# A change to a kernel

A Trainium2 kernel in Tile for eight cores. Each change is traced through the code before it is run; then its result is given, and at the end why.

## The inputs

From the reference program:

~~~python
D_MODEL = 1024
BATCH = 1
SEQ = 512
DEPTH = 2
MIX_WIDTH = D_MODEL
SSM_WIDTH = MIX_WIDTH // 2
POOL_WIDTH = MIX_WIDTH - SSM_WIDTH
SSM_GROUP = 16
SSM_GROUPS = SSM_WIDTH // SSM_GROUP
SSM_STATE = 64
POOL_WINDOWS = (2, 4, 8, 16)
POOL_GROUPS = 4
POOL_GROUP_WIDTH = POOL_WIDTH // POOL_GROUPS
PEER_HEADS = 8
PEER_N_KEYS = 128
PEER_N_EXPERTS = PEER_N_KEYS * PEER_N_KEYS
PEER_KEY_DIM = 256
PEER_HALF = PEER_KEY_DIM // 2
PEER_TOPK = 16
PEER_CHUNK = 128
RMS_EPS = 1e-6
DT_MIN = 1e-3
DT_MAX = 1e-1
kernel_name = 'hybrid_s5_pool_peer'
~~~

The reference program's inputs, by name, type and shape, before any split over the cores:

~~~text
x: bfloat16 [1, 512, 1024]
norm_mix: bfloat16 [2, 1024]
w_in: bfloat16 [2, 1024, 1024]
a_re: bfloat16 [2, 32, 64]
a_im: bfloat16 [2, 32, 64]
log_dt: bfloat16 [2, 32]
b_re: bfloat16 [2, 32, 64, 16]
b_im: bfloat16 [2, 32, 64, 16]
c_re: bfloat16 [2, 32, 16, 64]
c_im: bfloat16 [2, 32, 16, 64]
d_skip: bfloat16 [2, 32, 16]
w_glu: bfloat16 [2, 512, 512]
b_glu: bfloat16 [2, 512]
w_pool: bfloat16 [2, 4, 128, 128]
pool_scale: bfloat16 [2, 512]
g_out_ssm: bfloat16 [2, 512]
g_out_pool: bfloat16 [2, 512]
w_out: bfloat16 [2, 1024, 1024]
norm_ffn: bfloat16 [2, 1024]
w_q: bfloat16 [2, 1024, 2048]
k1: bfloat16 [2, 128, 128]
k2: bfloat16 [2, 128, 128]
u_experts: bfloat16 [2, 16384, 1024]
v_experts: bfloat16 [2, 16384, 1024]
norm_final: bfloat16 [1024]
~~~

## The kernel

This version passes the check below. Parts that the changes do not touch are left out, as marked.

~~~python
import numpy as np
import ml_dtypes
import concourse.bass as bass
import concourse.tile as tile
from concourse import mybir
from concourse.kernels.custom_comms.mesh import (
    tile_mesh_allgather_device,
    tile_mesh_alltoall_device,
)
ALL8 = ("core_a", "core_b", "hbm")
GROUPS = [list(range(8))]
FP = mybir.dt.float32
BF = mybir.dt.bfloat16
U32 = mybir.dt.uint32
I32 = mybir.dt.int32
ACT = mybir.ActivationFunctionType
ALU = mybir.AluOpType
AX = mybir.AxisListType
L = 2
TWO_PI = 6.283185307179586
MAGIC = 12582912.0
BIG = 1.0e6
PARTS = ((0, 48), (48, 64))
# ... lines 24 to 39 left out
def _bf(a):
    return np.asarray(a, dtype=np.float32).astype(ml_dtypes.bfloat16)
def _consts():
    pm = np.zeros((8, 128, 2, 144), np.float32)
    for core in range(8):
        win = (2, 4, 8, 16)[core // 2]
        for first in range(2):
            for tp in range(128):
                for t in range(tp, min(144, tp + win)):
                    cnt = min(t + 1, win) if first == 0 else win
                    pm[core, tp, first, t] = 1.0 / cnt
                pm[core, tp, first, tp] -= 1.0
# ... lines 52 to 54 left out
    cf["jv"] = np.tile(jv[None, :], (128, 1))
# ... lines 56 to 62 left out
    cb["ones"] = np.ones((128, 128))
    cb["halves"] = (k[:, None] // 64 == k[None, :] // 64) * np.where(k < 64, 0.25, 1.0)[:, None]
    vk = (k // 4) % 4
    cb["neg"] = -BIG * (k[:, None] // 4 == k[None, :] // 4).astype(np.float32)
    cb["iota"] = np.tile(k[None, :], (128, 1))
# ... lines 68 to 72 left out
def bc(ap, axis, n):
    a = ap.unsqueeze(axis)
    s = list(a.shape)
    s[axis] = n
    return a.to_broadcast(s)
def kernel(tc: tile.TileContext, ins: dict, outs: list) -> None:
    nc = tc.nc
    V, S, G, T = nc.vector, nc.scalar, nc.gpsimd, nc.tensor
    out = outs[0]
    pm, cf, cb = _consts()
    def cat(d):
        off, parts, o = {}, [], 0
        for n, a in d.items():
            off[n] = (o, o + a.shape[1])
            parts.append(a)
            o += a.shape[1]
        return off, np.concatenate(parts, axis=1)
# ... lines 90 to 95 left out
    ET = mybir.EngineType
    ORDERED = {ET.PE, ET.Activation, ET.DVE, ET.Pool, ET.SP}
    import contextlib
    with contextlib.ExitStack() as st:
        cp = st.enter_context(tc.tile_pool(name="cp", bufs=1))
        sp = st.enter_context(tc.tile_pool(name="sp", bufs=2))
        wp = st.enter_context(tc.tile_pool(name="wp", bufs=1))
        pp = st.enter_context(tc.tile_pool(name="pp", bufs=1, space=bass.MemoryType.PSUM))
        st.enter_context(tc.manual_schedule(engines=ORDERED))
        def ps_mm(name="mm", dt=FP, shape=(128, 512)):
            return pp.tile(list(shape), dt, name=name, tag="mm", bufs=2)
        def ps_um(name="um", dt=FP, shape=(128, 512)):
            return pp.tile(list(shape), dt, name=name, tag="um", bufs=3)
        def ps_tp(shape, dt=BF):
            return pp.tile(list(shape), dt, name="tp", tag="tp", bufs=1)
        def ps_sm(shape, dt=FP):
            return pp.tile(list(shape), dt, name="sm", tag="sm", bufs=2)
        bt = cp.tile([128, barr.shape[1]], BF, name="bt")
        nc.sync.dma_start(out=bt[:, 0:128], in_=b_d[:, 0:128])
        xin = sp.tile([64, 1024], BF, name="xin", tag="sB", bufs=1)
        nc.sync.dma_start(out=xin[:], in_=ins["x"][0, :, :])
        rowe = cp.tile([28, 128], BF, name="rowe")
# ... lines 118 to 124 left out
        ft = cp.tile([128, farr.shape[1]], FP, name="ft")
        nc.sync.dma_start(out=ft[:], in_=f_d[:, :])
        bnat = cp.tile([128, 2, 4, 16], BF, name="bnat")
        for ri, n in enumerate(("b_re", "b_im")):
            nc.gpsimd.dma_start(out=bnat[:, ri], in_=ins[n][:, :, :, :].rearrange("l (gp gl) p h -> (gl p) (l gp) h", gl=2))
        cnat = cp.tile([64, 2, 2, 64], BF, name="cnat")
        for ri, n in enumerate(("c_re", "c_im")):
            nc.gpsimd.dma_start(out=cnat[:, ri], in_=ins[n][:, :, :, :].rearrange("l g h p -> (g h) l p"))
        scrt = wp.tile([128, 8192], BF, name="scr0", tag="gr")
        rowl = cp.tile([58, 128], BF, name="rowl")
        V.memset(rowl[:], 0.0)
        CLs = [cp.tile([128, 2, 2, 8, 64], BF, name="CL", tag="CL%d" % l) for l in range(L)]
        C0s = [cp.tile([128, 2, 2, 64], BF, name="C0", tag="C0%d" % l) for l in range(L)]
# ... lines 138 to 141 left out
        def load_late():
            q2 = nc.sync
            q2.dma_start(out=rowl[56:58, 0:64], in_=ins["d_skip"][:, :, :].rearrange("l g h -> l (g h)"))
            q2.dma_start(out=rowl[56:58, 64:128], in_=ins["pool_scale"][:, :])
            q2.dma_start(out=rowl[0:16, :], in_=ins["norm_ffn"][:, :].rearrange("l (t p) -> (l t) p", p=128))
            q2.dma_start(out=rowl[16:24, :], in_=ins["norm_final"][:].rearrange("(t p) -> t p", p=128))
            q2.dma_start(out=rowl[24:40, 0:64], in_=ins["g_out_ssm"][:, :].rearrange("l (s p) -> (l s) p", p=64))
            q2.dma_start(out=rowl[24:40, 64:128], in_=ins["g_out_pool"][:, :].rearrange("l (s p) -> (l s) p", p=64))
            q2.dma_start(out=rowl[40:56, 0:64], in_=ins["b_glu"][:, :].rearrange("l (s p) -> (l s) p", p=64))
        def cF(n):
            return ft[:, foff[n][0]:foff[n][1]]
        def cB(n):
            return bt[:, boff[n][0]:boff[n][1]]
        ident, ones = cB("ident"), cB("ones")
        eps = cp.tile([128, 1], FP, name="eps")
        V.memset(eps[:], 1e-6)
        def load_win(l, gate=None):
            w = wp.tile([128, 8, 256], BF, name="win", tag="win")
            if gate is not None:
                G.tensor_copy(w[:, 0, 0:1], gate)
            src = ins["w_in"][l, :, :].rearrange("(t p) m -> p t m", p=128)
            nc.sync.dma_start(out=w[:, :, 0:64], in_=src[:, :, bass.ds(pid * 64, 64)])
            nc.sync.dma_start(out=w[:, :, 128:256], in_=src[:, :, bass.ds(512 + (pid // 2) * 128, 128)])
            wpl = wp.tile([128, 128], BF, name="wpl", tag="wpl")
            V.memset(wpl[:, 0:64], 0.0)
            nc.sync.dma_start(out=wpl[:, 64:128], in_=ins["w_pool"][l, 0, :, :])
            kn = wp.tile([128, 2, 128], BF, name="kn", tag="kn")
            nc.sync.dma_start(out=kn[:, 0], in_=ins["k1"][l, :, :])
            nc.sync.dma_start(out=kn[:, 1], in_=ins["k2"][l, :, :])
            return w, wpl, kn
        def twice(w):
            S.copy(w[:, :, 64:128], w[:, :, 0:64])
        def load_wg(l, gate=None):
            wg = wp.tile([64, 8, 512], BF, name="wg", tag="ag")
            if gate is not None:
                G.tensor_copy(wg[:, 0, 0:1], gate[0:64, 0:1])
            nc.sync.dma_start(out=wg[:], in_=ins["w_glu"][l, :, :].rearrange("(s p) m -> p s m", p=64))
            return wg
        def load_wo(l, halves=(0, 1), wo=None):
            if wo is None:
                wo = wp.tile([128, 8, 1024], BF, name="wo", tag="gs")
            for h in halves:
                nc.sync.dma_start(out=wo[64 * h:64 * h + 64],
                                  in_=ins["w_out"][l, 512 * h:512 * h + 512, :].rearrange("(s p) m -> p s m", p=64))
            return wo
        def hold(eng, dst, gate):
            if eng is S:
                S.copy(dst, gate)
            else:
                eng.tensor_copy(dst, gate)
        def load_wq(l, c, gate=None, eng=None):
            src = ins["w_q"][l, :, :].rearrange("(t p) m -> p t m", p=128)
            w = wp.tile([128, 8, 512], BF, name="wq", tag="vt", bufs=4)
            if gate is not None:
                hold(eng or G, w[:, 0, 0:1], gate)
            nc.sync.dma_start(out=w[:], in_=src[:, :, 512 * c:512 * c + 512])
            return w
        def load_v(l, c):
            src = ins["v_experts"][l, :, :].rearrange("(a p) d -> p a d", p=128)
            v = wp.tile([128, 16, 256], BF, name="vt", tag="vt", bufs=4)
            nc.sync.dma_start(out=v[:], in_=src[:, :, 256 * c:256 * c + 256])
            return v
        class UT:
            def __init__(self, l):
                self.src = ins["u_experts"][l, :, :].rearrange("(a p) d -> p a d", p=128)
                self.un, self.loaded, self.done, self.back = {}, 0, 0, []
                self.ut = None
            def load(self, gate=None, eng=None):
                e = self.loaded
                un = sp.tile([128, 2, 1024], BF, name="un", tag="un", bufs=2)
                if gate is not None:
                    hold(eng or G, un[:, 0, 0:1], gate[0:128, 0:1])
                nc.sync.dma_start(out=un[:], in_=self.src[:, e:e + 2])
                for i in range(2):
                    self.un[e + i] = un[:, i]
                self.loaded += 2
            def load4(self, gate=None, eng=None):
                e = self.loaded
                un = wp.tile([128, 4, 1024], BF, name="un4", tag="vt", bufs=4)
                if gate is not None:
                    hold(eng or G, un[:, 0, 0:1], gate[0:128, 0:1])
                nc.sync.dma_start(out=un[:], in_=self.src[:, e:e + 4])
                for i in range(4):
                    self.un[e + i] = un[:, i]
                self.loaded += 4
            def flush(self):
                for e, pt, eng in self.back:
                    if eng == "V":
                        V.tensor_copy(self.ut[:, :, e, :], pt[:])
                    else:
                        S.copy(self.ut[:, :, e, :], pt[:])
                self.back = []
            def turn(self, n, engs="S"):
                self.flush()
                for i in range(min(n, 2)):
                    e = self.done
                    if e >= 16 or e not in self.un:
                        return
                    if self.ut is None:
                        self.ut = wp.tile([128, 8, 16, 128], BF, name="ut", tag="ut")
                    pt = ps_um("pt", BF, (128, 8, 128))
                    for dt in range(8):
                        T.transpose(pt[:, dt], self.un[e][:, 128 * dt:128 * dt + 128], ident)
                    self.back.append((e, pt, engs[i % len(engs)]))
                    self.done += 1
            def fill(self, engs):
                for eng in engs:
                    self.turn(1, eng)
                    self.flush()
        prm = cp.tile([128, 86], FP, name="prm")
        prt = ps_sm([128, 28], BF)
        T.transpose(prt[:], rowe[:], ident[0:28, 0:28])
        xps = ps_tp([128, 8, 64])
        for dt in range(8):
            T.transpose(xps[:, dt], xin[:, 128 * dt:128 * dt + 128], ident[0:64, 0:64])
        V.tensor_copy(prm[:, 82:86], prt[:, 24:28])
        V.tensor_copy(prm[:, 72:80], prt[:, 16:24])
        V.tensor_copy(prm[:, 0:16], prt[:, 0:16])
        lre, lim, ldt = prm[:, 72:76], prm[:, 76:80], prm[:, 82:86]
        dtt = cp.tile([128, 4], FP, name="dtt")
        S.activation(dtt[:], ldt, ACT.Exp)
        lr = cp.tile([128, 4], FP, name="lr")
        th = cp.tile([128, 4], FP, name="th")
# ... lines 265 to 267 left out
        def halves_of(n):
            return [slice(0, n // 2), slice(n // 2, n)]
        def inv_root(ss, n):
            rows, cols = ss.shape
            k = 0.375 * 0.375
            r = sp.tile([128, 64], FP, name="rstd", tag="rstd")[0:rows, 0:cols]
            V.tensor_scalar(r, ss, 1.0 / (n * k), 1e-6 / k, ALU.mult, ALU.add)
            yi = sp.tile([128, 64], I32, name="yi", tag="y0")[0:rows, 0:cols]
            V.tensor_scalar(yi, r.bitcast(I32), -0.5, float(0x5F3759DF), ALU.mult, ALU.add)
            y = yi.bitcast(FP)
            u = sp.tile([128, 64], FP, name="nta", tag="nta")[0:rows, 0:cols]
# ... lines 279 to 283 left out
        def warm(func):
            d = sp.tile([128, 1], FP, name="warm", tag="warm")
            S.activation(d[:], eps[:], func)
        def rms_T(src, gcol, n, lhs, dst, between=lambda: None):
            cols = src.shape[2]
            sq = sp.tile([128, 8, 64], BF, name="sq", tag="sq", bufs=1)[:, :, 0:cols]
            ss = ps_sm([128, cols])
            for hs in halves_of(8):
                S.activation(sq[:, hs], src[:, hs], ACT.Square)
                for i in range(hs.start, hs.stop):
                    T.matmul(ss[:], lhs, sq[:, i], start=(i == 0), stop=(i == 7))
            sg = sp.tile([128, 8, 64], FP, name="sg", tag="sA", bufs=1)[:, :, 0:cols]
            V.tensor_tensor(sg, src, bc(gcol, 2, cols), op=ALU.mult)
            between()
            y = inv_root(ss[:], n)
            for hs in halves_of(8):
                V.tensor_tensor(dst[:, hs], sg[:, hs], bc(y, 1, 4), op=ALU.mult)
            return y
        class Mix:
            def __init__(self, l):
                self.l, self.w = l, None
                self.hall = wp.tile([128, 4096], BF, name="hall", tag="hall")
                self.rall = sp.tile([128, 512], FP, name="rall", tag="rall", bufs=1)
                self.ups = self.plp = self.u2 = None
            def part(self, p):
                a, b = PARTS[p]
                return (self.hall[:, 64 * a:64 * b].rearrange("p (r d t) -> p r d t", r=8, d=8),
                        self.rall[:, 8 * a:8 * b].rearrange("p (r t) -> p r t", r=8))
            def start(self, p, x, between=lambda: None, after=lambda: None):
# ... lines 313 to 317 left out
                xc = sp.tile([128, (512, 128)[p]], BF, name="xc", tag=("hn", "xc1")[p], bufs=1)[:, 0:8 * n]
                V.tensor_tensor(xc.rearrange("p (d t) -> p d t", d=8), xh, bc(prm[:, 8 * l:8 * l + 8], 2, n), op=ALU.mult)
                sq = sp.tile([128, 8, 64], BF, name="sqx", tag="sq", bufs=1)[:, :, a:b]
                S.activation(sq, xh, ACT.Square)
# ... lines 322 to 336 left out
            def both(self, x):
                l = self.l
                sq = sp.tile([128, 8, 64], BF, name="sqx", tag="sq", bufs=1)
                S.activation(sq[:], x, ACT.Square)
                xcs = []
                for p, (a, b) in enumerate(PARTS):
                    n = b - a
                    xc = sp.tile([128, (512, 128)[p]], BF, name="xc", tag=("hn", "xc1")[p], bufs=1)[:, 0:8 * n]
                    V.tensor_tensor(xc.rearrange("p (d t) -> p d t", d=8), x[:, :, a:b],
                                    bc(prm[:, 8 * l:8 * l + 8], 2, n), op=ALU.mult)
                    xcs.append(xc)
                ss = ps_sm([128, 64])
                for i in range(8):
                    T.matmul(ss[:], ones, sq[:, i], start=(i == 0), stop=(i == 7))
                def send():
# ... lines 352 to 354 left out
                    with tc.collective(replica_groups=GROUPS, shared_outs=hs + rs, sems=4) as cc:
                        pat = "R p f -> S p R f"
                        todo = [(d, m) for d, m in zip(hs, xcs)]
                        todo += [(d, y[:, a:b]) for d, (a, b) in zip(rs, PARTS)]
                        inc = [cc.remote_dma_broadcast_einops(d, m, remote_sem=sem, repeat=pat)
                               for (d, m), sem in zip(todo, cc.sems)]
                        for (d, _), sem, i in zip(todo, cc.sems, inc):
                            cc.wait_inc(sem, i, acquire=[d])
                    return y
                return send
            def project(self, p, mid=lambda: None, which=(0, 1)):
                if self.ups is None:
                    self.ups, self.plp = ps_mm("ups"), ps_mm("plp")
                hp, rp = self.part(p)
                a, b = PARTS[p]
                for i in which:
                    if i:
                        mid()
                    d = (self.ups, self.plp)[i][:].rearrange("p (s t) -> p s t", s=8)[:, :, a:b]
                    for dt in range(8):
                        T.matmul(d, self.w[:, dt, 128 * i:128 * i + 128], hp[:, :, dt],
                                 start=(dt == 0), stop=(dt == 7))
            def scale(self, p, which=(0, 1)):
                if self.u2 is None:
                    self.u2 = sp.tile([128, 513], BF, name="u2", tag="u2", bufs=1)
                    self.upT = sp.tile([128, 512], BF, name="upT", tag="upT", bufs=1)
# ... lines 381 to 392 left out
        NJ = 80
        w_next = load_win(0)
        utl = UT(0)
        utl.load()
        load_late()
        pmt = cp.tile([128, 288], BF, name="pmt")
# ... lines 399 to 403 left out
        mag = cp.tile([128, 4, 16], FP, name="mag")
        V.tensor_tensor(mag[:], bc(lr[:], 2, 16), bc(jv[:, 0:16], 1, 4), op=ALU.mult)
        S.activation(mag[:], mag[:], ACT.Exp)
        ang = cp.tile([128, 2, 4, NJ], FP, name="ang")
        rnd = scrt[:, 2048:3328].bitcast(FP).rearrange("p (a b c) -> p a b c", a=2, b=4)
        def angles(js, gs_, rnd_=None, V=V):
            nj, ng = js.stop - js.start, gs_.stop - gs_.start
            rn = rnd[:, :, gs_, js] if rnd_ is None else rnd_
            an = ang[:, :, gs_, js]
            V.tensor_tensor(an[:, 1], bc(th[:, gs_], 2, nj), bc(jv[:, js], 1, ng), op=ALU.mult)
            V.tensor_scalar(an[:, 0], an[:, 1], 0.25, None, ALU.add)
            V.tensor_scalar(rn, an, MAGIC, None, ALU.add)
            V.tensor_scalar(rn, rn, MAGIC, None, ALU.subtract)
            V.tensor_tensor(an, an, rn, op=ALU.subtract)
            return lambda: S.activation(an, an, ACT.Sin, scale=TWO_PI * (1 - 1e-7))
        sines = angles(slice(0, 16), slice(0, 4))
        sines2 = angles(slice(16, NJ), slice(0, 2),
# ... lines 421 to 424 left out
        den = cp.tile([128, 4], FP, name="den")
        t1 = cp.tile([128, 4], FP, name="t1")
        t2 = cp.tile([128, 4], FP, name="t2")
# ... lines 428 to 431 left out
        xT = sp.tile([128, 8, 64], FP, name="xT", tag="xT", bufs=2)
        utl.load4(send(), V)
        apw = cp.tile([128, 2, 4, 16], FP, name="apw")
        V.tensor_tensor(apw[:], ang[:, :, :, 0:16], bc(mag[:], 1, 2), op=ALU.mult)
        ab = apw[:, :, :, 8]
        num = cp.tile([128, 4], FP, name="num")
        V.tensor_scalar(num[:], ab[:, 0], -1.0, None, ALU.add)
        zz = cp.tile([128, 2, 4], FP, name="zz")
# ... lines 440 to 447 left out
        def cmul(tmp, dst_r, dst_i, ar, ai, br, bi, shape, neg_i=False, E=None, F=None):
            E, F = E or G, F or V
# ... lines 450 to 458 left out
            if neg_i:
                V.scalar_tensor_tensor(dst_i, tC, -1.0, tD, ALU.mult, ALU.subtract)
            else:
                V.tensor_tensor(dst_i, tC, tD, op=ALU.add)
        zb = cp.tile([128, 2, 4, 16], FP, name="zb")
        tmp0 = scrt[:, 5120:7168]
        cmul(tmp0, zb[:, 0], zb[:, 1], bc(zz[:, 0], 2, 16), bc(zz[:, 1], 2, 16), bnat[:, 0], bnat[:, 1], [4, 16], E=V)
        class Tables:
            def __init__(self, l):
                self.l = l
                self.CL, self.C0 = CLs[l], C0s[l]
# ... lines 470 to 483 left out
            def outputs(self, tmp, E, gps_, F=None):
                l = self.l
                for gp in gps_:
                    lg = l * 2 + gp
                    ar = bc(apw[:, 0, lg, 8:16], 2, 32)
                    ai = bc(apw[:, 1, lg, 8:16], 2, 32)
                    sl = slice(32 * gp, 32 * gp + 32)
                    cmul(tmp, self.CL[:, gp, 0, :, sl], self.CL[:, gp, 1, :, sl], ar, ai,
                         bc(cc[:, 0, l, sl], 1, 8), bc(cc[:, 1, l, sl], 1, 8), [8, 32], neg_i=True, E=E, F=F)
            def direct(self):
                for gp in range(2):
                    sl = slice(32 * gp, 32 * gp + 32)
                    G.tensor_copy(self.C0[:, gp, 0, sl], cc[:, 0, self.l, sl])
                    G.tensor_scalar(self.C0[:, gp, 1, sl], cc[:, 1, self.l, sl], -1.0, None, ALU.mult)
            def matrices(self):
                self.turned()
                for gp in range(2):
                    self.to_sbuf(gp, (S, V)[gp])
                self.kernels()
            def turned(self):
                l, BL = self.l, self.BL
                self.BT = cp.tile([128, 2, 2, 4, 128], BF, name="BT", tag="BT%d" % l)
                self.pts = []
                for gp in range(2):
                    pt = ps_tp([128, 2, 4, 128]) if gp else ps_um("pt", BF, (128, 2, 4, 128))
                    for ri in range(2):
                        for m in range(4):
                            T.transpose(pt[:, ri, m], BL[:, gp, ri, 2 * m:2 * m + 2].rearrange("p a b -> p (a b)"),
                                        ident)
                    self.pts.append(pt)
            def to_sbuf(self, gp, eng):
                if eng is S:
                    S.copy(self.BT[:, gp], self.pts[gp][:])
                else:
                    V.tensor_copy(self.BT[:, gp], self.pts[gp][:])
            def kernels(self):
# ... lines 520 to 527 left out
                self.KT = KT = cp.tile([64, 8, 64], BF, name="KT", tag="KT%d" % l)
                V.scalar_tensor_tensor(KT[:, 0], ident[0:64, 0:64], prm[0:64, 80 + l:81 + l], kps[:, 0],
                                       ALU.mult, ALU.add)
                V.tensor_copy(KT[:, 1:8], kps[:, 1:8])
# ... lines 532 to 545 left out
        cc = cp.tile([128, 2, 2, 64], FP, name="cc")
        def early():
            cT = ps_tp([128, 2, 2, 64])
            for ri in range(2):
                for l in range(2):
                    T.transpose(cT[:, ri, l], cms[:, ri, l].rearrange("p a b -> p (a b)"), ident[0:64, 0:64])
            S.copy(cc[:], cT[:])
            prt = ps_sm([128, 58], BF)
            T.transpose(prt[:], rowl[:], ident[0:58, 0:58])
            S.copy(prm[:, 80:82], prt[:, 56:58])
            S.copy(prm[:, 16:72], prt[:, 0:56])
            S.mul(prm[0:64, 40:72], prm[0:64, 40:72], 0.5)
        mix.project(0, early)
        t0_.inputs(scrt[:, 0:2048], scrt[:, 4096:5120], tmp0, V, (0,))
# ... lines 560 to 570 left out
        for l in range(L):
# ... lines 572 to 578 left out
            u2c = u2[:, 1:513].rearrange("p (c j) -> p c j", j=8)
            for gp in range(2):
                for ri in range(2):
                    for m in range(4):
                        T.matmul(xp[:, ri, gp], tb.BT[:, gp, ri, m], u2c[:, :, 2 * m],
                                 start=(m == 0), stop=(m == 3))
            upp = ps_tp([128, 4, 128])
            for i in range(4):
                T.transpose(upp[:, i], upT[:, 128 * i:128 * i + 128], ident)
            yps = ps_um("yps", shape=(64, 64, 8))
            u1c = u2[0:64, 1:513].rearrange("p (c j) -> p c j", j=8)
            for j in range(8):
                T.matmul(yps[:, :, j:8], tb.KT[:, j], u1c[:, :, 0:8 - j], start=(j == 0), stop=False)
            co = ang[:, 0, 2 * l:2 * l + 2, 16:80]
            si = ang[:, 1, 2 * l:2 * l + 2, 16:80]
            tA = sp.tile([128, 4, 2, 64], FP, name="rA", tag="sA", bufs=1)
            wv = sp.tile([128, 2, 2, 64], FP, name="wv", tag="wv", bufs=1)
            V.tensor_tensor(tA[:, 0], xp[:, 0], co, op=ALU.mult)
            V.tensor_tensor(tA[:, 1], xp[:, 1], si, op=ALU.mult)
            V.tensor_tensor(tA[:, 2], xp[:, 1], co, op=ALU.mult)
            V.tensor_tensor(tA[:, 3], xp[:, 0], si, op=ALU.mult)
            V.tensor_tensor(wv[:, 0], tA[:, 0], tA[:, 1], op=ALU.add)
            V.tensor_tensor(wv[:, 1], tA[:, 2], tA[:, 3], op=ALU.subtract)
            zv = sp.tile([128, 2, 2, 64], FP, name="zv", tag="zv", bufs=1)
            for ri in range(2):
                for gp in range(2):
                    V.tensor_tensor_scan(zv[:, ri, gp], mag[:, 2 * l + gp, 15:16].to_broadcast([128, 64]),
                                         wv[:, ri, gp], 0.0, ALU.mult, ALU.add)
            Sv = sp.tile([128, 2, 2, 64], BF, name="Sv", tag="Sv", bufs=1)
            V.memset(Sv[:, :, :, 0:1], 0.0)
            tB = sp.tile([128, 4, 2, 64], FP, name="rB", tag="sB", bufs=1)
            V.tensor_tensor(tB[:, 0], zv[:, 0], co, op=ALU.mult)
            V.tensor_tensor(tB[:, 1], zv[:, 1], si, op=ALU.mult)
            G.tensor_tensor(tB[:, 2], zv[:, 0], si, op=ALU.mult)
            V.tensor_tensor(tB[:, 3], zv[:, 1], co, op=ALU.mult)
            V.tensor_tensor(Sv[:, 0, :, 1:64], tB[:, 0, :, 0:63], tB[:, 1, :, 0:63], op=ALU.subtract)
            V.tensor_tensor(Sv[:, 1, :, 1:64], tB[:, 2, :, 0:63], tB[:, 3, :, 0:63], op=ALU.add)
            up = sp.tile([128, 4, 128], BF, name="up", tag="s3", bufs=1)
            S.copy(up[:], upp[:])
            pop = ps_mm("pop")
            for i in range(4):
                o = 0 if i == 0 else 144
                T.matmul(pop[:, 128 * i:128 * i + 128], up[:, i], pmt[:, o:o + 128], start=True, stop=(i == 0))
                if i:
                    o = 0 if i == 1 else 144
                    T.matmul(pop[:, 128 * i:128 * i + 16], up[:, i - 1], pmt[:, o + 128:o + 144], start=False, stop=True)
            pooled = sp.tile([128, 512], BF, name="pooled", tag="s1", bufs=1)
            S.copy(pooled[:], pop[:])
            utl.turn(2)
            mxp = ps_mm("mxp")
            yT = sp.tile([128, 512], BF, name="yT", tag="yT", bufs=1)
            ktp = ps_tp([128, 2, 128])
            for i in range(2):
                T.transpose(ktp[:, i], kn[:, i], ident)
            for j in range(8):
                for gp in range(2):
                    for ri in range(2):
                        T.matmul(yps[:, :, j], tb.CL[:, gp, ri, j], Sv[:, ri, gp],
                                 start=False, stop=(j == 7 and gp == 1 and ri == 1))
                if j == 3:
                    T.matmul(mxp[:], wpl[:], pooled[:], start=True, stop=True)
            utl.flush()
            S.activation(yT[64:128], mxp[64:128], ACT.Copy, scale=prm[64:128, 80 + l:81 + l])
            S.activation(yT[0:64], yps[:].rearrange("p c j -> p (c j)"), ACT.Gelu)
            kT = sp.tile([128, 2, 128], BF, name="kT", tag="kT", bufs=1)
            V.tensor_copy(kT[:], ktp[:])
            ym = sp.tile([128, 8, 64], BF, name="ym", tag="ym", bufs=1)
            tile_mesh_alltoall_device(tc, ym[:], yT[:].rearrange("p (r t) -> p r t", r=8), replica_groups=GROUPS)
            utl.turn(2, "VS")
            utl.flush()
            if l == 0:
                hold(V, wo[64:128, 0, 0:1], yT[64:128, 0:1])
                load_wo(0, (1,), wo)
                wqs = [load_wq(l, c) for c in range(2)]
            else:
                utl.load(yT, V)
                wqs += [load_wq(l, c) for c in range(1, 4)]
            gps = [ps_mm("gps", shape=(64, 4, 64)) for _ in range(2)]
            gt = sp.tile([64, 8, 64], BF, name="gt", tag="s1", bufs=1)
            yg = sp.tile([128, 8, 64], BF, name="yg", tag="s2", bufs=1)
            V.tensor_copy(yg[64:128], ym[64:128])
            for i, hs in enumerate(halves_of(8)):
                c0 = 40 + 8 * l + hs.start
                T.matmul(gps[i][:], rowl[32:58, 0:64], bc(ident[32:58, c0:c0 + 4], 2, 64), start=True, stop=False)
            for i, hs in enumerate(halves_of(8)):
                for so in range(hs.start, hs.stop):
                    for s in range(8):
                        T.matmul(gps[i][:, so - hs.start], wg[:, s, 64 * so:64 * so + 64], ym[0:64, s],
                                 start=False, stop=(so + 1 == hs.stop and s == 7))
                if i:
                    utl.turn(2, "S")
                S.activation(gt[:, hs], gps[i][:], ACT.Tanh, scale=0.5)
                V.scalar_tensor_tensor(yg[0:64, hs], gt[:, hs], 1.0, ym[0:64, hs], ALU.add, ALU.mult)
            mx = sp.tile([128, 8, 64], BF, name="mx", tag="s3", bufs=1)
            rms_T(yg[:], prm[:, 40 + 8 * l:48 + 8 * l], 512.0, cB("halves"), mx[:], lambda: (utl.turn(2), utl.turn(1)))
            hg = sp.tile([128, 8, 64], BF, name="hg", tag="s2", bufs=1)
            x1p = [ps_mm("x1p", shape=(128, 4, 64)) for _ in range(2)]
            x1 = sp.tile([128, 8, 64], FP, name="x1", tag="xT", bufs=2)
            for i, hs in enumerate(halves_of(8)):
                ds = [(dt, s) for s in range(4) for dt in range(4)] + [(dt, s) for dt in range(4) for s in range(4, 8)]
                for n, (dt, s) in enumerate(ds):
                    o = 128 * (hs.start + dt)
                    T.matmul(x1p[i][:, dt], wo[:, s, o:o + 128], mx[:, s], start=(n == 0), stop=(n == 31))
                V.tensor_tensor(x1[:, hs], x1p[i][:], xT[:, hs], op=ALU.add)
                g0 = 16 + 8 * l + hs.start
                G.tensor_tensor(hg[:, hs], x1[:, hs], bc(prm[:, g0:g0 + 4], 2, 64), op=ALU.mult)
            hf = sp.tile([128, 8, 64], BF, name="hf", tag="hn", bufs=1)
            qT = sp.tile([128, 2, 8, 4, 16], BF, name="qT", tag="qT", bufs=1)
            def query_sums(c, src):
                qps = ps_mm("qps", shape=(128, 2, 2, 64))
                for h in range(2):
                    for a in range(2):
                        for dt in range(8):
                            o = 256 * h + 128 * a
                            T.matmul(qps[:, h, a], wqs[c][:, dt, o:o + 128], src[:, dt], start=(dt == 0), stop=(dt == 7))
                return qps
            def query_out(c, qps, y=None):
                for a in range(2):
                    dst, s_ = qT[:, a, 2 * c:2 * c + 2], qps[:, :, a].rearrange("p h (t v) -> p h v t", v=4)
                    if y is None:
                        S.copy(dst, s_)
                    else:
                        V.tensor_tensor(dst, s_, bc(y.rearrange("p (t v) -> p v t", v=4), 1, 2), op=ALU.mult)
            qps = []
            def ahead():
                utl.turn(2)
                utl.turn(1)
                qps.append(query_sums(0, hg))
                if l:
                    qps.append(query_sums(1, hg))
            yq = rms_T(x1[:], prm[:, 16 + 8 * l:24 + 8 * l], 1024.0, ones, hf[:], ahead)
            hfa = wp.tile([128, 8, 8, 64], BF, name="hfa", tag="hall")
            tile_mesh_allgather_device(tc, hfa[:].rearrange("p r d t -> p r (d t)"),
                                       hf[:].rearrange("p d t -> p (d t)"),
                                       "R p f -> S p R f", replica_groups=GROUPS)
            utl.flush()
            utl.flush()
            ut = utl.ut
            gs = wp.tile([128, 8192], BF, name="gs", tag="gs")
            gr = wp.tile([128, 8192], BF, name="gr", tag="gr")
            ag = wp.tile([128, 16, 8, 64], BF, name="ag", tag="ag")
            def gpart(tl, p):
                a, b = PARTS[p]
                return tl[:, 128 * a:128 * b].rearrange("p (r e t) -> p r e t", r=8, e=16)
            def ppart(tl, p):
                a, b = PARTS[p]
                return tl[:, 64 * a:64 * b].rearrange("p (r d t) -> p r d t", r=8, d=8)
            VV = sp.tile([128, 4, 2, 16], FP, name="VV", tag="VV", bufs=1)
            II = sp.tile([128, 4, 2, 8], U32, name="II", tag="II", bufs=1)
            sc = sp.tile([128, 4, 2, 16], FP, name="sc", tag="sc", bufs=1)
            X = sp.tile([128, 4, 2, 4, 4], FP, name="X", tag="X", bufs=1)
            M = sp.tile([128, 8, 4, 8, 4], FP, name="M", tag="sA", bufs=1)
            def queries(c):
                query_out(c, query_sums(c, hf))
            def row_scores(j, sps=None):
                if sps is None:
                    sps = ps_sm([128, 2, 128])
                for a in range(2):
                    T.matmul(sps[:, a], qT[:, a, 2 * j:2 * j + 2].rearrange("p h v t -> p (h v t)"), kT[:, a],
                             start=True, stop=True)
                return sps
            def toplists(j, sps):
                scr = []
                for a in range(2):
                    V.max(VV[:, j, a, 0:8], sps[:, a])
                for a in range(2):
                    sc_ = sp.tile([128, 128], FP, name="scr", tag="scr", bufs=2)
                    V.match_replace(sc_[:], VV[:, j, a, 0:8], sps[:, a], -3.0e38)
                    scr.append(sc_)
                for a in range(2):
                    V.max_index(II[:, j, a], VV[:, j, a, 0:8], sps[:, a])
                for a in range(2):
                    V.max(VV[:, j, a, 8:16], scr[a][:])
            def selection():
                cand = sp.tile([128, 4, 56], FP, name="cand", tag="cand", bufs=1)
                v1, v2 = VV[:, :, 0], VV[:, :, 1]
                o = 0
                for (a0, na, nb) in ((0, 1, 16), (1, 1, 8), (2, 2, 5), (4, 4, 3), (8, 8, 1)):
                    dst = cand[:, :, o:o + na * nb].rearrange("p j (a b) -> p j a b", a=na)
                    V.tensor_tensor(dst, bc(v1[:, :, a0:a0 + na], 3, nb), bc(v2[:, :, 0:nb], 2, na), op=ALU.add)
                    o += na * nb
                best = sp.tile([128, 4, 16], FP, name="best", tag="best", bufs=1)
                for j in range(4):
                    V.max(best[:, j, 0:8], cand[:, j, 0:o])
                for j in range(4):
                    V.match_replace(cand[:, j, 0:o], best[:, j, 0:8], cand[:, j, 0:o], -3.0e38)
                for j in range(4):
                    V.max(best[:, j, 8:16], cand[:, j, 0:o])
                ex = sp.tile([128, 4, 16], FP, name="ex", tag="ex", bufs=1)
                V.tensor_tensor(ex[:], best[:], bc(best[:, :, 0], 2, 16), op=ALU.subtract)
                S.activation(ex[:], ex[:], ACT.Exp)
                tau = sp.tile([128, 4], FP, name="tau", tag="tau", bufs=1)
                ea = sp.tile([128, 4, 2], FP, name="ea", tag="ea", bufs=1)
                V.scalar_tensor_tensor(ea[:], VV[:, :, :, 0], -1.0, VV[:, :, :, 0], ALU.mult, ALU.max)
                V.tensor_tensor(tau[:], ea[:, :, 0], ea[:, :, 1], op=ALU.add)
                V.scalar_tensor_tensor(tau[:], tau[:], -4e-6, best[:, :, 15], ALU.mult, ALU.add)
                vr = VV[:, :, :, 0:4].rearrange("p j a r -> p a j r")
                V.tensor_tensor(X[:, 0], vr, bc(bc(best[:, :, 0], 1, 2), 3, 4), op=ALU.subtract)
                V.tensor_tensor(X[:, 1], bc(bc(tau[:], 1, 2), 3, 4), vr, op=ALU.subtract)
                V.tensor_copy(X[:, 2], II[:, :, :, 0:4].rearrange("p j a r -> p a j r"))
                Xv = X[:].rearrange("p q a j r -> p (q a) j r")
                def spread(q0, q1):
                    for j in range(4):
                        (V, G)[j % 2].tensor_tensor(M[:, q0:q1, j], bc(Xv[:, q0:q1, j], 2, 8),
                                        bc(bc(cF("xmask"), 1, q1 - q0), 3, 4), op=ALU.mult)
                spread(0, 6)
                rz = sp.tile([128, 4], FP, name="rz", tag="rz", bufs=1)
                V.tensor_reduce(rz[:], ex[:], axis=AX.X, op=ALU.add)
                V.reciprocal(rz[:], rz[:])
                V.tensor_tensor(M[:, 6].rearrange("p j m r -> p j (m r)"), bc(rz[:], 2, 32),
                                bc(cF("xm32"), 1, 4), op=ALU.mult)
            def transform(filler):
                scp = ps_sm([128, 8, 16])
                for qa in range(7):
                    T.matmul(scp[:, qa], M[:, qa].rearrange("p a b c -> p (a b c)"), cF("i16"), start=True, stop=True)
                    filler(1)
                V.tensor_copy(sc[:].rearrange("p q a t -> p (q a) t")[:, 0:7], scp[:, 0:7])
            gq = {}
            def one_hots(t):
                qe, om = [], []
                for a in range(2):
                    qx = sp.tile([128, 8, 4, 4], BF, name="qx", tag="qx", bufs=4)
                    G.tensor_copy(qx[:], bc(qT[:, 1 - a, :, :, t], 3, 4))
                    qe.append(qx)
                oa = sp.tile([128, 128], BF, name="oa", tag="oa")
                G.tensor_scalar(oa[:], cB("iota"), sc[:, 2, 0, t:t + 1], sc[:, 3, 0, t:t + 1], ALU.is_equal, ALU.mult)
                for a in range(2):
                    o_ = sp.tile([128, 4, 128], BF, name="om", tag="om", bufs=8)
                    V.tensor_scalar(o_[:].rearrange("p a b -> p (a b)"), cB("iotam"), sc[:, 2, a, t:t + 1],
                                    sc[:, 3, 0, t:t + 1], ALU.is_equal, ALU.mult)
                    om.append(o_)
                gq[t] = [qe, oa, om]
            def gate_scores(t):
                qe, oa, om = gq[t]
                dps = ps_sm([128, 2, 128])
                T.matmul(dps[:, 0], qe[0][:].rearrange("p a b c -> p (a b c)"), kT[:, 1], start=True, stop=True)
                T.matmul(dps[:, 1], cB("neg"), oa[:], start=True, stop=False)
                T.matmul(dps[:, 1], qe[1][:].rearrange("p a b c -> p (a b c)"), kT[:, 0], start=False, stop=True)
                ee = []
                for a in range(2):
                    e_ = sp.tile([128, 128], BF, name="ee", tag="ee", bufs=4)
                    S.activation(e_[:], dps[:, a], ACT.Exp, bias=sc[:, 0, a, t:t + 1])
                    ee.append(e_)
                gq[t] = [om, dps, ee]
            def gate_mask(t):
                om, dps, ee = gq[t]
                pe = []
                for a in range(2):
                    p_ = sp.tile([128, 128], BF, name="pe", tag="pe", bufs=4)
                    V.scalar_tensor_tensor(p_[:], dps[:, a], sc[:, 1, a, t:t + 1], ee[a][:], ALU.is_ge, ALU.mult)
                    pe.append(p_)
                gq[t] = [om, pe]
            def gate_merge(t):
                om, pe = gq.pop(t)
                gp_ = ps_mm("gp", shape=(128, 4, 128))
                T.matmul(gp_[:].rearrange("p a b -> p (a b)"), pe[0][:], om[0][:].rearrange("p a b -> p (a b)"),
                         start=True, stop=False)
                for v in range(4):
                    T.matmul(gp_[:, v], om[1][:, v], pe[1][:], start=False, stop=(v == 3))
                p = 0 if 4 * t < PARTS[0][1] else 1
                o = 4 * t - PARTS[p][0]
                dst = gpart(gs, p)[:, :, :, o:o + 4].rearrange("p r e t -> p (r e) t")
                S.copy(dst, gp_[:].rearrange("p v i -> p i v"))
            def send_gates(p):
                tile_mesh_alltoall_device(tc, gpart(gr, p).rearrange("p s e t -> p s (e t)"),
                                          gpart(gs, p).rearrange("p r e t -> p r (e t)"), replica_groups=GROUPS)
            def apply_gates(p, es):
                a, b = PARTS[p]
                for e in es:
                    a_ = ag[:, e:e + 4, :, a:b]
                    V.tensor_tensor(a_, a_, gpart(gr, p)[:, :, e:e + 4].rearrange("p s e t -> p e s t"), op=ALU.mult)
            class Work:
                def __init__(self):
                    self.it = self.run()
                    self.aps = {}
                    self.n = 0
                def run(self):
                    for e in range(16):
                        self.aps[e] = aps = ps_tp([128, 8, 64], FP) if e % 4 == 3 else ps_um("aps", shape=(128, 8, 64))
                        for dt in range(8):
                            T.matmul(aps[:], ut[:, dt, e], hfa[:, :, dt], start=(dt == 0), stop=(dt == 7))
                            yield
                def go(self, n):
                    for _ in range(n):
                        next(self.it, None)
                    self.n += n
                def upto(self, n):
                    self.go(max(n - self.n, 0))
                def act(self, e):
                    S.activation(ag[:, e], self.aps.pop(e)[:], ACT.Gelu)
            def second(p, pss, vt):
                a, b = PARTS[p]
                for dt in range(8):
                    ops = ps_um("ops", shape=(128, 8, b - a))
                    for e in range(16):
                        T.matmul(ops[:], vt[dt // 2][:, e, 128 * (dt % 2):128 * (dt % 2) + 128], ag[:, e, :, a:b],
                                 start=(e == 0), stop=(e == 15))
                        if e < 15:
                            yield
                    S.copy(pss[:, :, dt], ops[:])
                    yield
            def send_partials(p, pss):
                tile_mesh_alltoall_device(tc, ppart(gr, p).rearrange("p s d t -> p s (d t)"),
                                          pss.rearrange("p r d t -> p r (d t)"), replica_groups=GROUPS)
            def adv(it, n):
                for _ in range(n):
                    next(it, None)
            x2 = sp.tile([128, 8, 64], FP, name="x2", tag="xT", bufs=2)
            def residual(p):
                a, b = PARTS[p]
                x2p = ps_sm([128, 8, b - a])
                for s in range(8):
                    T.matmul(x2p[:], ident, ppart(gr, p)[:, s], start=(s == 0), stop=(s == 7))
                V.tensor_tensor(x2[:, :, a:b], x2p[:], x1[:, :, a:b], op=ALU.add)
            W = Work()
            query_out(0, qps[0], yq)
            s0 = row_scores(0)
            if l:
                query_out(1, qps[1], yq)
            else:
                queries(1)
                wqs.append(load_wq(l, 2, qT[:, 0, 0, 0, 0:1], V))
                wqs.append(load_wq(l, 3))
                utl.load4()
                w_next = load_win(1)
            if l:
                utl.load(qT[:, 0, 2, 0, 0:1], V)
            s1 = row_scores(1)
            if l:
                queries(2)
            toplists(0, s0)
            toplists(1, s1)
            if l:
                toplists(2, row_scores(2, ps_tp([128, 2, 128], FP)))
            warm(ACT.Gelu)
            W.go(12)
            if l == 0:
                queries(2)
                W.go(4)
                toplists(2, row_scores(2, ps_tp([128, 2, 128], FP)))
            W.act(0)
            queries(3)
            vt = [load_v(l, c) for c in range(4)]
            W.go(4)
            toplists(3, row_scores(3))
            W.act(1)
            W.upto(24)
            utl.turn(2, "S")
            W.upto(32)
            utl.flush()
            W.act(2)
            W.act(3)
            warm(ACT.Exp)
            selection()
            utl.turn(2, "S")
            utl.flush()
            W.go(8 if l else 4)
            transform(W.go)
            def step(t, filler, n):
                if 0 <= t - 3 < 16:
                    gate_merge(t - 3)
                if 0 <= t - 2 < 16:
                    gate_mask(t - 2)
                if t < 16:
                    one_hots(t)
                if 0 <= t - 1 < 16:
                    gate_scores(t - 1)
                filler(n)
            for t, n in zip(range(0, 6), (3, 3, 1, 1, 1, 1) if l else (4, 4, 1, 1, 1, 1)):
                step(t, W.go, n)
            W.upto(64)
            for e in range(4, 7):
                W.act(e)
            W.upto(72)
            W.act(7)
            W.upto(80)
            W.act(8)
            W.act(9)
            warm(ACT.Exp)
            W.upto(84)
            for t in range(6, 15):
                step(t, W.go, 2)
            send_gates(0)
            W.go(5)
            while W.aps:
                W.act(min(W.aps))
                W.go(8)
            warm(ACT.Exp)
            apply_gates(0, range(0, 16, 4))
            mix = None if last else Mix(l + 1)
            hb = wp.tile([128, 4096], BF, name="hb", tag="hall") if last else mix.hall
            V0 = second(0, ppart(hb, 0), vt)
            for t in range(15, 19):
                step(t, lambda n: adv(V0, n), 14)
            send_gates(1)
            if not last:
                twice(w_next[0])
                utl = UT(l + 1)
                utl.load()
                utl.load()
                wo = load_wo(l + 1)
            apply_gates(1, range(0, 16, 4))
            if not last:
                tb = tabs[l + 1]
                tmp1 = sp.tile([128, 2048], BF, name="tmp1", tag="sA", bufs=1)
                sines = angles(slice(16, NJ), slice(2, 4),
                               gr[:, 7168:7680].bitcast(FP).rearrange("p (a b c) -> p a b c", a=2, b=2))
                sines()
                V.memset(gr[:, 4096:6144], 0.0)
                tb.inputs(gr[:, 4096:6144], gr[:, 6144:7168], tmp1, V, (0, 1))
                tb.outputs(tmp1, V, (0, 1))
                adv(V0, 24)
                for _ in range(4):
                    utl.fill("S")
                    adv(V0, 8)
                utl.load()
                utl.load()
            adv(V0, 1000)
            send_partials(0, ppart(hb, 0))
            V1 = second(1, ppart(hb, 1), vt)
            if not last:
                adv(V1, 48)
                residual(0)
                mix.w = w_next[0]
                mix.start(0, x2, lambda: adv(V1, 32))
                adv(V1, 1000)
                send_partials(1, ppart(hb, 1))
                utl.load4()
                wg = load_wg(l + 1)
                mix.project(0, which=(0,))
                mix.scale(0, (0,))
                residual(1)
                mix.start(1, x2, between=tb.turned, after=lambda: mix.project(0, which=(1,)))
                for gp in range(2):
                    tb.to_sbuf(gp, S)
                mix.scale(0, (1,))
                mix.project(1)
                mix.scale(1)
                tb.kernels()
                rg = mix.rall[:, 448:449]
                wqs = [load_wq(l + 1, 0, gate=rg)]
            else:
                def final(p):
                    a, b = PARTS[p]
                    n = b - a
                    sg = sp.tile([128, 512], BF, name="fo", tag="hn", bufs=1)[:, 0:8 * n].rearrange("p (d t) -> p d t", d=8)
                    sq = sp.tile([128, 8, 64], BF, name="sq", tag="sq", bufs=1)[:, :, 0:n]
                    V.tensor_tensor(sg, x2[:, :, a:b], bc(prm[:, 32:40], 2, n), op=ALU.mult)
                    S.activation(sq, x2[:, :, a:b], ACT.Square)
                    if p == 0:
                        adv(V1, 18)
                    ss = ps_sm([n, 1])
                    for i in range(8):
                        T.matmul(ss[:], sq[:, i], ones[:, 0:1], start=(i == 0), stop=(i == 7))
                    fps = ps_tp([n, 8, 128])
                    for dt in range(8):
                        T.transpose(fps[:, dt], sg[:, dt], ident)
                    y = inv_root(ss[:], 1024.0)
                    fs = sp.tile([n, 1024], BF, name="fs", tag="sB", bufs=1)
                    V.tensor_scalar(fs[:], fps[:].rearrange("p a b -> p (a b)"), y, None, ALU.mult)
                    fall = wp.tile([n, 8, 1024], BF, name="fall", tag=("gs", "ag")[p])
                    tile_mesh_allgather_device(tc, fall[:], fs[:], "R p f -> S p R f", replica_groups=GROUPS)
                    return fall
                def store(p, fall, q):
                    a, b = PARTS[p]
                    q.dma_start(out=out[0, :, :].rearrange("(s t) d -> t s d", s=8)[a:b], in_=fall[:])
# ... lines 1045 to 1054 left out
~~~

## The check

Each version is built for the chip and then run in the instruction-level simulator with its race detector on. The run must end, and the outputs must be finite and agree with the reference within bounds. A version can fail by a data race, a semaphore race, a deadlock, NaN or inf, wrong values, a read of memory that it has not written, or a refusal by the build. The simulator fills memory that was never written with NaN and refuses most reads of bytes that still belong to an earlier tile. Tile gives a tile its slot at its first write; tiles of one tag take their slots in the order in which the code first writes them, while other ready work may be reordered; a deadlock over slots is found when the kernel is built.

## Change 1, to the kernel above

~~~diff
--- before.py
+++ after.py
@@ -670,7 +670,7 @@
                 S.activation(gt[:, hs], gps[i][:], ACT.Tanh, scale=0.5)
                 V.scalar_tensor_tensor(yg[0:64, hs], gt[:, hs], 1.0, ym[0:64, hs], ALU.add, ALU.mult)
             mx = sp.tile([128, 8, 64], BF, name="mx", tag="s3", bufs=1)
-            rms_T(yg[:], prm[:, 40 + 8 * l:48 + 8 * l], 512.0, cB("halves"), mx[:], lambda: (utl.turn(2), utl.turn(1)))
+            rms_T(yg[:], prm[:, 40 + 8 * l:48 + 8 * l], 512.0, cB("halves"), mx[:], lambda: (utl.turn(2), utl.turn(l)))
             hg = sp.tile([128, 8, 64], BF, name="hg", tag="s2", bufs=1)
             x1p = [ps_mm("x1p", shape=(128, 4, 64)) for _ in range(2)]
             x1 = sp.tile([128, 8, 64], FP, name="x1", tag="xT", bufs=2)
@@ -701,8 +701,9 @@
                         V.tensor_tensor(dst, s_, bc(y.rearrange("p (t v) -> p v t", v=4), 1, 2), op=ALU.mult)
             qps = []
             def ahead():
-                utl.turn(2)
-                utl.turn(1)
+                if l:
+                    utl.turn(2)
+                    utl.turn(1)
                 qps.append(query_sums(0, hg))
                 if l:
                     qps.append(query_sums(1, hg))
@@ -896,6 +897,7 @@
             if l:
                 query_out(1, qps[1], yq)
             else:
+                utl.turn(1, "S")
                 queries(1)
                 wqs.append(load_wq(l, 2, qT[:, 0, 0, 0, 0:1], V))
                 wqs.append(load_wq(l, 3))
@@ -904,6 +906,7 @@
             if l:
                 utl.load(qT[:, 0, 2, 0, 0:1], V)
             s1 = row_scores(1)
+            utl.flush()
             if l:
                 queries(2)
             toplists(0, s0)
@@ -933,7 +936,7 @@
             utl.turn(2, "S")
             utl.flush()
             W.go(8 if l else 4)
-            transform(W.go)
+            transform((lambda n: None) if l else W.go)
             def step(t, filler, n):
                 if 0 <= t - 3 < 16:
                     gate_merge(t - 3)
@@ -944,7 +947,7 @@
                 if 0 <= t - 1 < 16:
                     gate_scores(t - 1)
                 filler(n)
-            for t, n in zip(range(0, 6), (3, 3, 1, 1, 1, 1) if l else (4, 4, 1, 1, 1, 1)):
+            for t, n in zip(range(0, 6), (4, 4, 2, 2, 2, 2) if l else (4, 4, 1, 1, 1, 1)):
                 step(t, W.go, n)
             W.upto(64)
             for e in range(4, 7):
~~~

### Trace

1. Hunks in order.
- The `between` lambda of `rms_T` changes `utl.turn(1)` to `utl.turn(l)`. It touches PSUM tag `um` (3 slots), tile `ut`, and the counters `done` and `back`.
- `ahead` runs its two `turn` calls only when `l` is nonzero. Same tiles.
- At `l == 0`, `utl.turn(1, "S")` is added before `queries(1)`: eight PE transposes into a `um` tile, and a later ScalarE copy to `ut`.
- `utl.flush()` is added after `s1 = row_scores(1)`, for both layers.
- For `l == 1`, `transform` receives an empty filler in place of `W.go`.
- The step fillers for `l == 1` become 4, 4, 2, 2, 2, 2. This changes when `aps` tiles of tags `um` and `tp` are opened.

2. Layer 1 turn count. `for _ in range(4): utl.fill("S")` gives 4. Then come turns of 2, 2 ("VS") and 2, reaching 10, if the omitted lines at the head of the layer add none. `between` with `l = 1` is `turn(2), turn(1)`, reaching 13, exactly as before. `ahead` still runs both calls. Four `load` (8), one `load4` (12) and `utl.load(yT, V)` give 14 loaded, so `ahead` reaches 14 and `if e >= 16 or e not in self.un: return` stops the rest. After `utl.load(qT...)`, the turn at `W.upto(24)` brings 16. The added `flush` at `l = 1` comes after two flushes with no turn between them, so `back` is empty and nothing is emitted.

3. Layer 0, `turn(0)`. `turn(n)` calls `self.flush()` first, and `range(min(0, 2))` is empty. The two pending `um` tiles of `turn(2)` are therefore copied to `ut` by ScalarE at once. Their transposes precede them in program order, and the copies wait for them. No index or slot goes wrong.

4. Layer 0 total: are all 16 blocks still turned before `W` reads `ut[:, dt, e]`? Printed turns inside the layer before the change: 2, 2, 2, 2+1, 2+1, then 2 and 2, which is 16 blocks at most. After: 2, 2, 2, 2, 0, then the added 1, then 2 and 2, which is 13. With H blocks turned in omitted lines ahead of these, the new total is 13 + H, subject to what is loaded. If H were 0, blocks 13 to 15 of `ut` would never be written and `W` would read them.

5. What bounds H? Printed layer 0 loads are `utl.load()` (2), `utl.load4(send(), V)` (4) and the `load4` after `queries(1)` (4). Sixteen blocks are needed, so six come from omitted lines, and 12 are loaded before that last `load4`. The final two `turn(2, "S")` take four blocks, so the passing code needs `done == 12` ahead of them. That holds for every H from 0 up, because of the cap at 12. The printed lines alone do not fix H.

6. How the change behaves for each H. With H = 3, the old `between` ended at 3+6+3 = 12 and `ahead` found nothing loaded. The new `between` ends at 11, the guarded `ahead` keeps block 11 from being taken there, and the added `turn(1, "S")` takes block 11. The sum is preserved and all four blocks of the last `load4` are turned. With H of 4 or more the added turn finds nothing loaded and is harmless. With H of 0 to 2 the total is 13 to 15. The method `fill(self, engs)` loops over a string of engines, while the only printed use passes one letter, so an omitted multi-letter call ahead of layer 0 is compatible with the code. This is not proof; lines 560 to 578 and the others are left out. The guard on `ahead` is needed for a deferral of exactly one turn, which fits H = 3.

7. `vt` slots at layer 0 (4). `wq2`, `wq3` and `un4` need slots that earlier `un4` and `wq` tiles leave. Could a late transpose hold one? The added turn is issued before `queries(1)`, and hence before those first writes. With block 11 turned there, every earlier `un4` tile is fully read at that point of the PE stream, and `wq0` has been read by `query_sums(0, hg)`. PE needs `wq2` only in `queries(2)`, later. No cycle for H of at least 3.

8. `um` slots around the added turn. The two flushes after the gather leave `back` empty and earlier `pt` tiles have their copies issued. The new `pt` takes one slot. Its copy comes after the ScalarE copies of `queries(1)`, which read `qps` from tag `mm`; PE writes that without needing `um`. `row_scores(1)` writes `sm` from `qT`, which those earlier copies fill. Then `flush` frees `pt` before `W.go(12)` opens `aps` 0 and 1. At `W.upto(24)`, block 2 plus two `pt` make three, as before. The wait graph closes without a loop.

9. Is `ut` written in time? The moved block's copy is issued before `W.go(12)`, and `W` reads it only when it reaches that `e` (11 with H = 3), with Tile adding the wait. `ut = utl.ut` is bound earlier, after `done` is positive, so it is not `None`. The source `un` tile is not reloaded until layer 1's loads, behind this read.

10. Operands of the added turn: the transposes write BF tiles of [128, 8, 128], which is 2048 bytes, one bank. ScalarE reads PSUM and writes SBUF, which is legal. GpSimd touches none of it.

11. Layer 1 fillers. `W.upto(32)` then `W.go(8)` gives 40 (blocks 0 to 4). Formerly 7 in `transform` and 10 in steps made 57; now 0 and 16 make 56. At 56, blocks 4, 5 and 6 are open in `um`: three tiles, three slots. `W.upto(64)` opens block 7 in `tp`, whose holder, block 3, was released by `W.act(3)`. Then `W.act(4..6)` follows before block 8. Middle trip: step 2 raises 48 to 50 and opens block 6 in the third slot, with no fourth request.

12. Does anything else depend on the removed filler? `transform` writes seven disjoint 16-column ranges of one `sm` tile with `start=True, stop=True`. Each is complete in itself, so the bit clearing that the Trainium skill describes for a `first_mm` matmul does not disturb finished data. The VectorE copy still waits on all seven.

13. Weighing. Layer 1 closes on counts, and the slots and order in layer 0 close for the new turn. The riskiest access is `W` reading the last blocks of `ut` in layer 0. It closes through `utl.turn(1, "S")` and the two `turn(2, "S")` if at least three blocks were turned in omitted lines. The guard plus one re-added turn fits that case exactly. If fewer were turned, the first failure would be an unwritten read of `ut`, or a slot deadlock. The forecast is a pass, with that doubt kept.

Verdict before the run: it passes the check (chance of passing: 70 in 100).

### Result

The version passed the check.

## Why change 1 passed

A near version deadlocked:

~~~text
concourse.bass_interp.DeadlockException: Deadlock detected!
Tile aps_1018 (needed by I-1019, InstMatmult from kernel.py::860) is waiting for a slot of tag 'um' of pool 'pp' (bufs=3); all of that tag's slots are held by aps_1009, pt_966, pt_975.
Tile vt_1113 (needed by I-1114, InstDMACopy from kernel.py::202) is waiting for a slot of tag 'vt' (without tag= or offset=, a tile's tag is its name) of pool 'wp' (bufs=4); all of that tag's slots are held by un4_955, vt_1111, wq_950, wq_953.
If the tiles on a line above must be live at the same time, raise bufs= for their tag or give some of them another tag.
[cut]
~~~

From that version to this one:

~~~diff
--- before.py
+++ after.py
@@ -898,4 +898,5 @@
                 query_out(1, qps[1], yq)
             else:
+                utl.turn(1, "S")
                 queries(1)
                 wqs.append(load_wq(l, 2, qT[:, 0, 0, 0, 0:1], V))
@@ -905,7 +906,6 @@
             if l:
                 utl.load(qT[:, 0, 2, 0, 0:1], V)
-            if l == 0:
-                utl.turn(2, "S")
             s1 = row_scores(1)
+            utl.flush()
             if l:
                 queries(2)
~~~

The easiest place to break is PSUM tag `um`, with three slots, during layer 0's `W.go(12)`. A transposed tile keeps its slot until its copy to `ut`, and `turn` only queues that copy; a later `flush` issues it.

The near version called `utl.turn(2, "S")` before `row_scores(1)` with no flush afterwards. The message lists the holders: `pt_966`, `pt_975` and `aps_1009`, with `aps_1018`, very likely W's second tile, waiting. The copies of the two `pt` tiles come only with the `turn` after `W.upto(24)`. `W.act(0)`, which would free `aps_1009`, stands on ScalarE behind the `S.copy` of `queries(2)`. TensorE reaches those matmuls only after `W.go(12)`. `ORDERED` keeps both streams in code order, so the wait closes on itself. The `vt_1113` line likely follows: `queries(2)`, which reads the third `wq`, never runs.

This version turns one block earlier and calls `utl.flush()` after `s1 = row_scores(1)`, before `W.go(12)`. All three slots can then serve W. One unflushed tile plus the first two `aps` would also count to three (not run).

The rule is in the code and the message: a slot is freed only after its last reader, and the holders' last readers must not all wait, through data or a fixed engine order, for the instruction that waits for the slot.

On a chip. No chip run of this version is shown, and a pass in the simulator leaves that open.

The trace in hindsight. The forecast was right. Step 8 decided it, placing the copy by `flush` "before `W.go(12)` opens `aps` 0 and 1". It did not name the ScalarE order that makes two unflushed tiles fatal: `W.act(0)` behind `queries(2)`. Recounted: layer 0 turns 13 printed blocks, and in layer 1 the matmuls of `W` issued by the end of the six steps go from 57 to 56. Steps 5 to 7 rested on left-out lines; H = 3 was a guess. The pass settles that at least three blocks were turned there, since 13 + H must reach 16, but not the exact H. Step 9's "not reloaded until layer 1's loads" also rests on which unprinted load brought block 11.

To carry over. When transposes with deferred copies are moved ahead of work sharing their PSUM tag, count the slots held until the flush is issued, and, where that work would find them all held, check that the holders' copies or releases do not all stand, in an ordered engine's stream, behind work that needs the blocked engine.
